# A change to a kernel

A Trainium2 kernel in Tile. Each change is traced through the code before it is run; then its result is given, and at the end why.

## The inputs

From the reference program:

~~~python
D_MODEL = 1024
BATCH = 1
SEQ = 512
DEPTH = 1
N_MIXERS = 2
NORM_EPS = 1e-6
ADA_STD = 0.5
MLA_HEADS = 8
Q_LORA = 256
KV_LORA = 256
QK_NOPE = 128
QK_ROPE = 64
V_HEAD = 128
ROPE_THETA = 10000.0
Q_BLOCK = 128
MLA_SCALE = (QK_NOPE + QK_ROPE) ** -0.5
MLA_IN_DIM = Q_LORA + KV_LORA + QK_ROPE
SSM_INNER = 2 * D_MODEL
SSM_HEAD_DIM = 64
SSM_HEADS = SSM_INNER // SSM_HEAD_DIM
SSM_GROUPS = 8
SSM_HPG = SSM_HEADS // SSM_GROUPS
SSM_STATE = 128
SSM_CONV = 4
SSM_CONV_DIM = SSM_INNER + 2 * SSM_GROUPS * SSM_STATE
SSM_IN_DIM = SSM_INNER + SSM_CONV_DIM + SSM_HEADS
SSM_CHUNK = 128
N_EXPERTS = 32
TOP_K = 4
EXPERT_FF = D_MODEL
SWIGLU_LIMIT = 7.0
SWIGLU_ALPHA = 1.702
MOE_BLOCK = 256
kernel_name = "hybrid_mla_ssd_moe_adaln"
~~~

The reference program's inputs, by name, type and shape:

~~~text
x: float32 [1, 512, 1024]
c: float32 [1, 1024]
positions: int32 [1, 512]
w_mod: float32 [1, 1024, 6144]
b_mod: float32 [1, 6144]
g_mix_norm: float32 [1, 1024]
g_ffn_norm: float32 [1, 1024]
mla_w_in: float32 [1, 1024, 576]
mla_g_q: float32 [1, 256]
mla_g_kv: float32 [1, 256]
mla_w_q_up: float32 [1, 256, 1536]
mla_w_kv_up: float32 [1, 256, 2048]
mla_w_out: float32 [1, 1024, 1024]
ssm_w_in: float32 [0, 1024, 6176]
ssm_conv_w: float32 [0, 4, 4096]
ssm_conv_b: float32 [0, 4096]
ssm_dt_bias: float32 [0, 32]
ssm_a_log: float32 [0, 32]
ssm_d: float32 [0, 32]
ssm_g_norm: float32 [0, 2048]
ssm_w_out: float32 [0, 2048, 1024]
moe_w_router: float32 [1, 1024, 32]
moe_b_router: float32 [1, 32]
moe_w_gate_up: float32 [1, 32, 1024, 2048]
moe_b_gate_up: float32 [1, 32, 2048]
moe_w_down: float32 [1, 32, 1024, 1024]
moe_b_down: float32 [1, 32, 1024]
g_final: float32 [1024]
~~~

## The kernel

This version passes the check below. Parts that the changes do not touch are left out, as marked.

~~~python
import math
from contextlib import ExitStack
import numpy as np
import concourse.bass as bass
import concourse.tile as tile
from concourse import mybir
from concourse._compat import with_exitstack
FT = mybir.dt.float32
FR = mybir.dt.float32r
BF = mybir.dt.bfloat16
I32 = mybir.dt.int32
U32 = mybir.dt.uint32
AF = mybir.ActivationFunctionType
OP = mybir.AluOpType
PSUM = bass.MemoryType.PSUM
DRAM = bass.MemoryType.DRAM
S, D, H = 512, 1024, 8
NT, KD = S // 128, D // 128
E, K, F = 32, 4, 1024
EPS = 1e-6
SCALE = 192 ** -0.5
# ... lines 22 to 28 stand in the diff
    c = np.zeros((128, NCONST), np.float32)
    p = np.arange(128)
    c[:, C_ID:C_ID + 128] = np.eye(128)
    c[:, C_MASK:C_MASK + 128] = np.where(p[:, None] >= p[None, :], 0.0, -1e30)
    c[:, C_TRI:C_TRI + 128] = p[:, None] < p[None, :]
    c[:, C_DUP:C_DUP + 128] = p[:, None] % 64 == p[None, :] % 64
    for b in range(4):
        sel = p[:, None] == 32 * b + p[None, :] % 32
        c[:, C_SELC + 128 * b:C_SELC + 128 * (b + 1)] = sel
        c[:, C_SELS + 128 * b:C_SELS + 128 * (b + 1)] = np.where(p[None, :] % 64 < 32, -1.0, 1.0) * sel
# ... lines 39 to 41 left out
def pieces(v, quanta):
    out = []
    for q in quanta:
        h = math.floor(v / 2.0 ** q) * 2.0 ** q
        out.append(h)
# ... lines 47 to 49 left out
def trunk(ctx, tc, a, out, dbg=None):
    nc = tc.nc
    V, A, PE, G, SY = nc.vector, nc.scalar, nc.tensor, nc.gpsimd, nc.sync
    dbg = dbg or {}
    pool = lambda st, name, bufs=1, **kw: st.enter_context(tc.tile_pool(name=name, bufs=bufs, **kw))
    const = pool(ctx, "const")
    ring = pool(ctx, "ring", RING1)
    dram = pool(ctx, "dram", space=DRAM)
    ctx.enter_context(tc.manual_schedule())
    def split(src, hi, lo):
        A.activation(hi, src, AF.Copy)
        V.tensor_tensor(lo, src, hi.bitcast(FT), OP.subtract)
    def mm3(ps, w, x, start, stop):
        PE.matmul(ps, w[0], x[0], start=start, stop=False)
        PE.matmul(ps, w[0], x[1], start=False, stop=False)
        PE.matmul(ps, w[1], x[0], start=False, stop=stop)
    def rsqrt(st, name, v):
        n = v.shape[1]
        y = st.tile([128, n], FT, name=name + "y")
        t = st.tile([128, n], FT, name=name + "t")
        V.tensor_scalar(y.bitcast(I32), v.bitcast(I32), 1, None, op0=OP.logical_shift_right)
        V.tensor_scalar(y.bitcast(I32), y.bitcast(I32), -1.0, float(0x5f3759df), op0=OP.mult, op1=OP.add)
        for i in range(4):
            V.tensor_tensor(t, y, y, OP.mult)
            V.scalar_tensor_tensor(t, t, -0.5, v, op0=OP.mult, op1=OP.mult)
# ... lines 75 to 81 stand in the diff
    brow = const.tile([128, E], FT, name="brow")
    G.dma_start(brow, a["rows"][:, 6144:6176].to_broadcast([128, E]))
    x1d, h2d, gt2d = dram.tile([S, D], FT, name="x1d"), dram.tile([S, D], FT, name="h2d"), dram.tile([1, D], FT, name="gt2d")
    accd = dram.tile([S + 128, D], FT, name="accd")
    ph1 = ExitStack()
    ab = ExitStack()
    abp = pool(ab, "abp", side="right")
    p1 = pool(ph1, "p1")
    w1 = pool(ph1, "w1", 2)
    q1 = pool(ph1, "q1", 2, space=PSUM)
    q1l = pool(ph1, "q1l", space=PSUM)
    SY.dma_start(cst, a["consts"][:, :512])
    ct = p1.tile([128, KD], FT, name="ct")
    G.dma_start(ct, a["ct"])
    xt = p1.tile([128, NT, D], FT, name="xt")
    for t in range(NT):
        SY.dma_start(xt[:, t], a["x"][t * 128:(t + 1) * 128])
    sel = p1.tile([128, NCONST - 512], FT, name="sel")
    G.dma_start(sel, a["consts"][:, 512:])
    pos = p1.tile([128, 128], I32, name="pos")
    for b in range(4):
        G.dma_start(pos[32 * b:32 * b + 32], a["positions"][:, 128 * b:128 * (b + 1)].to_broadcast([32, 128]))
    small = p1.tile([128, 28], FT, name="small")
    G.dma_start(small, a["small"])
    bT, gmix, gq, gkv = small[:, 0:16], small[:, 16:24], small[:, 24:26], small[:, 26:28]
    V.memset(ones, 1.0)
    V.tensor_copy(identb, ident)
    V.tensor_copy(maskb, cst[:, C_MASK:C_MASK + 128])
    A.activation(cond, ct, AF.Silu)
    def mod_load(g, k):
        w = ring.tile([128, 2048], FT, name="ring")
        SY.dma_start(w, a["w_mod"][k * 128:(k + 1) * 128, g * 2048:(g + 1) * 2048])
# ... lines 114 to 119 left out
    ss = p1.tile([128, NT], FT, name="ss")
    junk = p1.tile([128, D], FT, name="junk")
# ... lines 122 to 124 left out
    for t in range(NT):
        A.activation(junk, xt[:, t], AF.Square, accum_out=ss[:, t:t + 1])
    V.tensor_scalar(ss, ss, 1.0 / D, EPS, op0=OP.mult, op1=OP.add)
    rsqrt(p1, "rx", ss)
    xnT = p1.tile([128, KD, S], FT, name="xnT")
    for t in range(NT):
        if t % 2 == 0:
            mod_step(acc, mw[t // 2], t // 2)
        xn = w1.tile([128, D], FT, name="xn")
        V.tensor_scalar(xn, xt[:, t], ss[:, t:t + 1], None, op0=OP.mult)
        for g in range(2):
            pt = q1.tile([128, 4, 128], FT, name="pt")
            for k in range(4):
                PE.transpose(pt[:, k], xn[:, (4 * g + k) * 128:(4 * g + k + 1) * 128], ident)
            A.activation(xnT[:, 4 * g:4 * g + 4, t * 128:(t + 1) * 128], pt, AF.Copy)
    for k in range(2, KD):
        w = mod_load(0, k)
        mod_step(acc, w, k)
    for g in range(3):
        w = ring.tile([128, 2048], FT, name="ring")
        n = 3 if g < 2 else 2
        SY.dma_start(w[:, :n * 640].rearrange("p (k c) -> p k c", k=n),
                     a["w_in"][g * 384:g * 384 + n * 128].rearrange("(k p) c -> p k c", p=128))
        w_in += [w[:, i * 640:(i + 1) * 640] for i in range(n)]
    pm = p1.tile([128, 16], FT, name="pm")
    for g in range(4):
        pt = q1.tile([128, 4, 128], FT, name="pt")
        for k in range(4):
            PE.transpose(pt[:, k], acc[:, (4 * g + k) * 128:(4 * g + k + 1) * 128], ident)
        V.tensor_reduce(pm[:, 4 * g:4 * g + 4], pt, axis=mybir.AxisListType.X, op=OP.add)
    m0 = p1.tile([128, 16], FT, name="m0")
    V.tensor_tensor(m0, pm, bT, OP.add)
# ... lines 157 to 160 left out
    big = 4096.0 * 2.0 * math.pi
    cs = pieces(big, (8, 1, -6, -13, -20))
# ... lines 163 to 165 left out
    step = lambda f, *x, **kw: rot.append(lambda: f(*x, **kw))
    ts = lambda o, i, c0, c1, **kw: step(V.tensor_scalar, o, i, c0, c1, **kw)
    sub = lambda o, n, c: step(V.scalar_tensor_tensor, o, n, -c, r, op0=OP.mult, op1=OP.add)
    step(V.tensor_copy, r, pos)
    ts(r, r, sel[:, C_INVF - 512:C_INVF - 511], None, op0=OP.mult)
    ts(n1, r, 1.0 / big, MAGIC, op0=OP.mult, op1=OP.add)
    ts(n1, n1, MAGIC, None, op0=OP.subtract)
    for c in cs[:3]:
        sub(r, n1, c)
    sub(n2, n1, big - sum(cs[:3]))
    ts(n2, n2, 0.5 / math.pi, MAGIC, op0=OP.mult, op1=OP.add)
    ts(n2, n2, MAGIC, None, op0=OP.subtract)
    for n, c in ((n2, ds[0]), (n1, cs[3]), (n1, cs[4]), (n2, ds[1]), (n1, cs[5]), (n2, ds[2])):
        sub(r, n, c)
    ts(r, r, lim, -lim, op0=OP.min, op1=OP.max)
    ts(n1, r, -1.0, None, op0=OP.mult)
    step(V.tensor_tensor, n1, n1, r, OP.max)
    ts(n1, n1, -1.0, math.pi / 2, op0=OP.mult, op1=OP.add)
    step(A.activation, n2, r, AF.Sin)
    step(A.activation, n1, n1, AF.Sin)
    pl = [q1l.tile([128, S], FT, name=f"lat{m}") for m in range(5)]
    for k in range(KD):
        wH = w1.tile([128, 640], FR, name="wH")
        wL = w1.tile([128, 640], FR, name="wL")
        split(w_in[k], wH, wL)
        hf = w1.tile([128, S], FT, name="hf")
        hH = w1.tile([128, S], FR, name="hH")
        hL = w1.tile([128, S], FR, name="hL")
        V.tensor_scalar(hf, xnT[:, k], m0[:, 8 + k:9 + k], m0[:, k:k + 1], op0=OP.mult, op1=OP.add)
        split(hf, hH, hL)
        for m in range(5):
            c = slice(m * 128, (m + 1) * 128)
            mm3(pl[m], (wH[:, c], wL[:, c]), (hH, hL), k == 0, k == KD - 1)
        for f in rot[:4]:
            f()
        del rot[:4]
    CC = abp.tile([128, S], FT, name="CC")
    SS = abp.tile([128, S], FT, name="SS")
    for src, c, dst in ((n1, C_SELC, CC), (n2, C_SELS, SS)):
        pt = q1.tile([128, 4, 128], FT, name="pt")
        for b in range(4):
            PE.matmul(pt[:, b], sel[:, c - 512 + b * 128:c - 512 + (b + 1) * 128], src, start=True, stop=True)
        A.activation(dst, pt.rearrange("p a b -> p (a b)"), AF.Copy)
    latH = abp.tile([128, 4, S], FR, name="latH")
    latL = abp.tile([128, 4, S], FR, name="latL")
    sq = [p1.tile([128, S], FT, name=f"sq{m}") for m in range(4)]
    for m in (2, 3, 0, 1):
        A.activation(sq[m], pl[m], AF.Square)
        if m < 2:
            A.activation(latH[:, m], pl[m], AF.Copy, scale=gq[:, m:m + 1])
# ... lines 216 to 218 left out
    for i in (1, 0):
        pt = q1.tile([128, 4, 128], FT, name="pt")
        for t in range(NT):
            PE.transpose(pt[:, t], sq[2 * i + 1][:, t * 128:(t + 1) * 128], ident)
        V.tensor_reduce(rl[:, 4 * i:4 * i + 4], pt, axis=mybir.AxisListType.X, op=OP.add)
        V.scalar_tensor_tensor(latL[:, i], pl[i], gq[:, i:i + 1], latH[:, i].bitcast(FT), op0=OP.mult, op1=OP.subtract)
    V.tensor_scalar(rl, rl, 1.0 / 256, EPS, op0=OP.mult, op1=OP.add)
    rsqrt(p1, "rl", rl)
    sq_scale = abp.tile([128, NT], FT, name="sq_scale")
    V.tensor_scalar(sq_scale, rl[:, 0:4], SCALE, None, op0=OP.mult)
    kr = p1.tile([128, S], FT, name="kr")
    V.tensor_tensor(kr[0:64], pl[4][0:64], CC[0:64], OP.mult)
    V.tensor_tensor(kr[64:128], pl[4][64:128], SS[64:128], OP.mult)
    pb = q1.tile([128, 4, 128], FT, name="pt")
    for t in range(NT):
        PE.matmul(pb[:, t], rl[:, 4 + t:5 + t].to_broadcast([128, 128]), ident, start=True, stop=True)
    rb = w1.tile([128, S], FT, name="rb")
    A.activation(rb, pb.rearrange("p a b -> p (a b)"), AF.Copy)
    for m in range(2, 4):
        ln = w1.tile([128, S], FT, name="ln")
        V.scalar_tensor_tensor(ln, pl[m], gkv[:, m - 2:m - 1], rb, op0=OP.mult, op1=OP.mult)
        split(ln, latH[:, m], latL[:, m])
    pk = q1.tile([128, 4, 128], FT, name="pt").rearrange("p a b -> p (a b)")
    PE.matmul(pk, cst[:, C_DUP:C_DUP + 128], kr, start=True, stop=True)
    krH = abp.tile([128, S], FR, name="krH")
    krL = abp.tile([128, S], FR, name="krL")
    split(pk, krH, krL)
    if "latH" in dbg:
        SY.dma_start(dbg["latH"], latH.bitcast(FT))
        SY.dma_start(dbg["latL"], latL.bitcast(FT))
        SY.dma_start(dbg["krH"], krH.bitcast(FT))
        SY.dma_start(dbg["krL"], krL.bitcast(FT))
        SY.dma_start(dbg["rl"], rl)
        SY.dma_start(dbg["CC"], CC)
        SY.dma_start(dbg["SS"], SS)
    ph1.close()
    hd = ExitStack()
    op_ = ExitStack()
    opool = pool(op_, "opool")
    p2 = pool(hd, "p2")
    w2 = pool(hd, "w2", 2)
    qS = pool(hd, "qS", 3, space=PSUM)
    qP = pool(hd, "qP", 2, space=PSUM)
    qT_ = pool(hd, "qT", 2, space=PSUM)
    qO = pool(hd, "qO", 1, space=PSUM)
    oH = opool.tile([128, H, S], FR, name="oH")
    oL = opool.tile([128, H, S], FR, name="oL")
    pT = [[p2.tile([128, 1408], FR, name=f"pT{i}{j}") for j in range(2)] for i in range(2)]
    for i in range(2):
        for j in range(2):
            V.memset(pT[i][j][:, 896:1024].bitcast(U32), 0)
    zero = oL[:, 6:8].rearrange("p a b -> p (a b)").bitcast(FT)
    V.memset(zero, 0.0)
    for t in range(NT + 1):
        G.dma_start(accd[t * 128:(t + 1) * 128], zero)
# ... lines 274 to 278 left out
    def load_up(p):
        raw = ring.tile([128, 2, 1024], FT, name="ring")
        SY.dma_start(raw, a["up"][p].rearrange("(k p) c -> p k c", p=128))
        wH = p2.tile([128, 2, 1024], FR, name="upH")
        wL = p2.tile([128, 2, 1024], FR, name="upL")
        for c in (slice(QR, KN), slice(QN, QR), slice(KN, VV), slice(VV, 1024)):
            split(raw[:, :, c], wH[:, :, c], wL[:, :, c])
        up[p] = (wH, wL)
    def project(ps, p, c, m):
        wH, wL = up[p]
        for k in range(2):
            mm3(ps, (wH[:, k, c:c + 128], wL[:, k, c:c + 128]), (latH[:, m + k], latL[:, m + k]), k == 0, k == 1)
    def rope_q(p):
        po = qP.tile([128, S], FT, name="prod")
        project(po, p, QR, 0)
        t1 = p2.tile([128, S], FT, name="t1")
        V.tensor_tensor(t1, po, CC, OP.mult)
        pw = qP.tile([128, S], FT, name="prod")
        project(pw, p, QW, 0)
        t2 = p2.tile([128, S], FT, name="t2")
        V.tensor_tensor(t2, pw, SS, OP.mult)
        V.tensor_tensor(t1, t1, t2, OP.add)
        qrS[p] = (p2.tile([128, S], FR, name="qrH"), p2.tile([128, S], FR, name="qrL"))
        split(t1, *qrS[p])
    def values(p):
        wH, wL = up[p]
        vS[p] = (p2.tile([128, NT, 256], FR, name="vH"), p2.tile([128, NT, 256], FR, name="vL"))
        for g in range(2):
            ps = qP.tile([128, 2, 256], FT, name="prod")
            for j in range(2):
                t = slice((2 * g + j) * 128, (2 * g + j + 1) * 128)
                for k in range(2):
                    mm3(ps[:, j], (latH[:, 2 + k, t], latL[:, 2 + k, t]), (wH[:, k, VV:], wL[:, k, VV:]), k == 0, k == 1)
            split(ps, vS[p][0][:, 2 * g:2 * g + 2], vS[p][1][:, 2 * g:2 * g + 2])
    def queries_keys(h):
        p, j = divmod(h, 2)
        qk = []
        for c, m, n in ((QN, 0, "q"), (KN, 2, "k")):
            ps = qP.tile([128, S], FT, name="prod")
            project(ps, p, c + 128 * j, m)
            x = (w2.tile([128, S], FR, name=n + "H"), w2.tile([128, S], FR, name=n + "L"))
            split(ps, *x)
            qk.append(x)
        hs[h] = qk
    PB, RS = {}, {}
    def scores(h):
        p, j = divmod(h, 2)
        (qH, qL), (kH, kL) = hs[h]
        r = slice(64 * j, 64 * j + 64)
        qrH, qrL = qrS[p]
        pb = w2.tile([128, 1280], FT, name="pb")
        mx = w2.tile([128, 3, NT], FT, name="mx")
        PB[h] = pb
        for i in range(NT):
            b = slice(i * 128, i * 128 + 128)
            n, m = NS[i], (i + 1) * 128
            ps = qS.tile([128, S], FT, name="s")
            mm3(ps[:, :n], (qH[:, b], qL[:, b]), (kH[:, :n], kL[:, :n]), True, False)
            mm3(ps[:, :n], (qrH[r, b], qrL[r, b]), (krH[r, :n], krL[r, :n]), False, False)
            PE.matmul(ps[:, b], identb, maskb, start=False, stop=True)
            V.tensor_reduce(mx[:, 0, i:i + 1], ps[:, :m], axis=mybir.AxisListType.X, op=OP.max)
            V.scalar_tensor_tensor(mx[:, 1, i:i + 1], mx[:, 0, i:i + 1], -1.0, sq_scale[:, i:i + 1], op0=OP.mult, op1=OP.mult)
            A.activation(pb[:, PB_AT[i]:PB_AT[i] + m], ps[:, :m], AF.Exp, bias=mx[:, 1, i:i + 1], scale=sq_scale[:, i:i + 1],
                         accum_out=mx[:, 2, i:i + 1])
        RS[h] = mx
    def normalise(h):
        mx, pb = RS[h], PB[h]
        V.reciprocal(mx[:, 2], mx[:, 2])
        for i in range(NT):
            m = (i + 1) * 128
            b = slice(PB_AT[i], PB_AT[i] + m)
            V.tensor_scalar(pb[:, b], pb[:, b], mx[:, 2, i:i + 1], None, op0=OP.mult)
    def turn(h):
        pb, (tH, tL) = PB[h], pT[h % 2]
        for g in ((0,), (1,), (3, 2)):
            ps = qT_.tile([128, S], FT, name="pt")
            n = 0
            for j in g:
                for i in range(j, NT):
                    PE.transpose(ps[:, n:n + 128], pb[:, PB_AT[i] + j * 128:PB_AT[i] + (j + 1) * 128], ident)
                    n += 128
            c = PT_AT[g[0]]
            split(ps[:, :n], tH[:, c:c + n], tL[:, c:c + n])
    def mix(h):
        p, j = divmod(h, 2)
        (vH, vL), (tH, tL) = vS[p], pT[h % 2]
        ps = qO.tile([128, S], FT, name="o")
        d = slice(128 * j, 128 * j + 128)
        for kb, q0, c in ((0, 0, 0), (1, 128, 512), (2, 256, 1152), (3, 256, 896)):
            n = S - q0
            mm3(ps[:, q0:], (vH[:, kb, d], vL[:, kb, d]), (tH[:, c:c + n], tL[:, c:c + n]), kb == 0, kb == 3)
        split(ps, oH[:, h], oL[:, h])
    macc = {}
    modr = {}
    def mod_part(i):
        g, k = 1 + i // KD, i % KD
# ... lines 375 to 390 stand in the diff
    scores(0)
    values(0)
    for h in range(H):
        if h + 1 < H:
            if h % 2:
                load_up((h + 1) // 2)
                rope_q((h + 1) // 2)
            normalise(h)
            queries_keys(h + 1)
            turn(h)
# ... lines 401 to 407 stand in the diff
                values((h + 1) // 2)
        else:
            normalise(h)
            mod_part(2 * h)
# ... lines 412 to 605 stand in the diff
    nring = [0]
    def chunk():
        i = nring[0] % (RING1 + RING2)
        nring[0] += 1
        return ring.tile([128, 2048], FT, name="ring") if i < RING1 else ring2.tile([128, 2048], FT, name="ring2")
    bt = m4.tile([64, 2 * F + D], FR, name="bt")
    for src, c0, n in ((a["b_gu"], 0, 2 * F), (a["b_dn"], 2 * F, D)):
        raw = chunk()
        SY.dma_start(raw[0:32, :n], src)
        A.activation(bt[0:32, c0:c0 + n], raw[0:32, :n], AF.Copy)
# ... lines 616 to 623 stand in the diff
        xT[b] = (m4.tile([128, KD, 128], FR, name="xH"), m4.tile([128, KD, 128], FR, name="xL"))
        for g in range(2):
            pt = qt5.tile([128, 4, 128], FT, name="pt")
            for k in range(4):
                PE.transpose(pt[:, k], rowtok[b][:, (4 * g + k) * 128:(4 * g + k + 1) * 128], ident)
            split(pt, xT[b][0][:, 4 * g:4 * g + 4], xT[b][1][:, 4 * g:4 * g + 4])
    def bias(ps, b, cols):
        for i, c in enumerate(cols):
            PE.matmul(ps[:, i], selx[:, b:b + 1].to_broadcast([64, 128]), bt[:, c:c + 512], start=True, stop=False)
    def load(kind, j, src):
        raw = chunk()
        if kind < 2:
            w = src("w_gu")[2 * j * 128:(2 * j + 2) * 128].rearrange("(k p) (s h c) -> p k s h c", k=2, s=2, h=2)
            for k in range(2):
                SY.dma_start(raw[:, k * 1024:(k + 1) * 1024].rearrange("p (s c) -> p s c", s=2), w[:, k, :, kind])
        else:
            r0 = (4 * (kind - 2) + 2 * j) * 128
            SY.dma_start(raw.rearrange("p (k c) -> p k c", k=2),
# ... lines 642 to 648 stand in the diff
        n = (4, 4, 2, 2)[kind]
        if j == 0 and kind < 3:
            ps_of[b, kind] = q5.tile([128, 2, 512], FT, name=("ga", "gb", "dn")[kind])
            bias(ps_of[b, kind], b, (512 * kind if kind < 2 else 2 * F, F + 512 * kind if kind < 2 else 2 * F + 512))
        ps = ps_of[b, min(kind, 2)]
        for k in range(2):
            kk = 2 * j + k
            x = xT[b] if kind < 2 else aT[b, kind - 2]
            end = j == n - 1 and k == 1 and kind != 2
            for xx, ww, last in ((x[0], w[0], False), (x[0], w[1], False), (x[1], w[0], end)):
                for i in range(2):
                    PE.matmul(ps[:, i], xx[:, kk], ww[:, k, i], start=False, stop=last)
    ps_of, gl, pts = {}, {}, {}
    def act1(b, half):
        ps = ps_of[b, half]
        g = m4.tile([128, 512], FT, name="g")
        u = m4.tile([128, 512], FT, name="u")
        V.tensor_scalar(g, ps[:, 0], 7.0, None, op0=OP.min)
        A.activation(g, g, AF.Silu, scale=1.702)
        V.tensor_scalar(u, ps[:, 1], 7.0, -7.0, op0=OP.min, op1=OP.max)
# ... lines 669 to 671 left out
        V.scalar_tensor_tensor(g, u, 1.0, g, op0=OP.add, op1=OP.mult)
    def act3(b, half):
        g, u = gl[b, half]
        pt = qt5.tile([128, 4, 128], FT, name="pt")
        for k in range(4):
            PE.transpose(pt[:, k], g[:, k * 128:(k + 1) * 128], ident)
        pts[b, half] = pt
    def act4(b, half):
        pt = pts[b, half]
        h, l = m4.tile([128, 4, 128], FR, name=f"aH{half}"), m4.tile([128, 4, 128], FR, name=f"aL{half}")
        A.activation(h, pt, AF.Copy, scale=1.0 / 1.702)
        V.scalar_tensor_tensor(l, pt, 1.0 / 1.702, h.bitcast(FT), op0=OP.mult, op1=OP.subtract)
        aT[b, half] = (h, l)
    def put(b):
        y = g4.tile([128, D], FT, name="y")
        A.activation(y, ps_of[b, 2].rearrange("p a b -> p (a b)"), AF.Copy, scale=gates[:, b:b + 1])
        G.indirect_dma_start(out=accd, out_offset=bass.IndirectOffsetOnAxis(ap=to[:, b:b + 1], axis=0),
                             in_=y, in_offset=None, compute_op=OP.add)
    def run(slots, src, after, ahead=AHEAD):
# ... lines 691 to 693 left out
                b, kind, j = slots[i]
                ws[i] = parts(load(kind, j, src(b)))
        for i in range(ahead):
            prepare(i)
        for i, (b, kind, j) in enumerate(slots):
            product(b, kind, j, ws.pop(i))
            todo = after(b, kind, j)
            for f in todo[0]:
                f()
# ... lines 703 to 708 stand in the diff
        if at == (0, 0) and b and b < NEXP:
            then += [lambda: act3(b - 1, 1), lambda: act4(b - 1, 1)]
        if at == (0, 3):
            first += [lambda: act1(b, 0)]
            then += [lambda: act2(b, 0)]
        if at == (1, 0):
            if b:
                first += [lambda: put(b - 1)]
            then += [lambda: act3(b, 0), lambda: act4(b, 0)]
        if at == (0, 1) and b + 1 < NEXP:
            then += [lambda: gather(b + 1)]
        if at == (1, 3):
            first += [lambda: act1(b, 1)]
            if b + 1 < NEXP:
                first += [lambda: turn_x(b + 1)]
            then += [lambda: act2(b, 1)]
        if at == (2, 1) and b == NEXP - 1:
# ... lines 726 to 731 stand in the diff
        slots += [(b, 0, j) for j in range(4)]
        if b:
            slots += [(b - 1, 3, j) for j in range(2)]
        slots += [(b, 1, j) for j in range(4)] + [(b, 2, j) for j in range(2)]
# ... lines 736 to 748 stand in the diff
                first, then = [lambda: act1(b, 0)], [lambda: act2(b, 0)]
            if (kind, j) == (1, 0):
                then = [lambda: act3(b, 0), lambda: act4(b, 0)]
            if (kind, j) == (1, 3):
                first, then = [lambda: act1(b, 1)], [lambda: act2(b, 1)]
            if (kind, j) == (2, 1):
                then = [lambda: act3(b, 1), lambda: act4(b, 1)]
            return first, then
        run([(b, 0, j) for j in range(4)] + [(b, 1, j) for j in range(4)] + [(b, 2, j) for j in range(2)]
            + [(b, 3, j) for j in range(2)], lambda b: e, after)
        put(b)
    conds = ExitStack()
    for j in range(NX - 1):
        conds.enter_context(tc.If(nx > j))
        extra(j)
    conds.close()
    mo.close()
    fs = ExitStack()
    f1 = pool(fs, "f1", 1)
    f2 = pool(fs, "f2", NT)
    gt = f1.tile([128, D], FT, name="gt")
    SY.dma_start(gt, gt2d.to_broadcast([128, D]))
    gf = f1.tile([128, D], FT, name="gf")
    SY.dma_start(gf, a["rows"][:, 5120:6144].to_broadcast([128, D]))
    sf = f1.tile([128, NT], FT, name="sf")
    xs = []
    for t in range(NT):
        tok = slice(t * 128, (t + 1) * 128)
        xx = f2.tile([128, D], FT, name="xx")
        yy = f2.tile([128, D], FT, name="yy")
        xs.append(xx)
        SY.dma_start(yy, accd[tok])
        SY.dma_start(xx, x1d[tok])
        V.tensor_tensor(yy, yy, gt, OP.mult)
        V.tensor_tensor(xx, xx, yy, OP.add)
        A.activation(yy, xx, AF.Square, accum_out=sf[:, t:t + 1])
    V.tensor_scalar(sf, sf, 1.0 / D, EPS, op0=OP.mult, op1=OP.add)
    rsqrt(f1, "rf", sf)
    for t in range(NT):
        V.scalar_tensor_tensor(xs[t], xs[t], sf[:, t:t + 1], gf, op0=OP.mult, op1=OP.mult)
        SY.dma_start(out[t * 128:(t + 1) * 128], xs[t])
    fs.close()
def layout(i):
# ... lines 792 to 796 left out
    flat = lambda v: v.reshape(256, 4, -1)
    up = np.concatenate([
        flat(q[..., :128]), flat(q[..., 128:]),
        flat(np.concatenate([q[..., 160:], q[..., 128:160]], -1)),
        flat(kv[..., :128]), flat(kv[..., 128:])], -1)
    small = np.concatenate([cols(f("b_mod")[0, :2048]), cols(f("g_mix_norm")[0]), cols(f("mla_g_q")[0]),
                            cols(f("mla_g_kv")[0])], 1)
    return {
# ... lines 805 to 807 left out
        "up": up.transpose(1, 0, 2), "w_out": f("mla_w_out")[0],
        "rows": np.concatenate([f("b_mod")[0, 2048:], f("g_ffn_norm")[0], f("g_final"), f("moe_b_router")[0]])[None],
# ... lines 810 to 812 left out
def kernel(**inputs):
# ... lines 814 to 821 left out
    out = nc.dram_tensor("out_0", (S, D), FT, kind="ExternalOutput").ap()
# ... lines 823 to 825 left out
    return r.results[0]["out_0"].reshape(1, S, D)
~~~

## The check

Each version is built for the chip and then run in the instruction-level simulator with its race detector on. The run must end, and the outputs must be finite and agree with the reference within bounds. A version can fail by a data race, a semaphore race, a deadlock, NaN or inf, wrong values, a read of memory that it has not written, or a refusal by the build. The simulator fills memory that was never written with NaN and refuses most reads of bytes that still belong to an earlier tile. Tile gives a tile its slot at its first write; tiles of one tag take their slots in the order in which the code first writes them, while other ready work may be reordered; a deadlock over slots is found when the kernel is built.

## Change 1, to the kernel above

~~~diff
--- before.py
+++ after.py
@@ -22,7 +22,7 @@
 MAGIC = 12582912.0
 NB = E + 16
 NEXP = E
-RING1, RING2, NSPL, AHEAD = 6, 4, 4, 3
+RING1, RING2, NH, NL, AHEAD = 6, 4, 4, 3, 3
 C_ID, C_MASK, C_TRI, C_DUP, C_SELC, C_SELS, C_INVF = 0, 128, 256, 384, 512, 1024, 1536
 NCONST = 1544
 def constants():
@@ -75,7 +75,7 @@
             V.scalar_tensor_tensor(v if i == 3 else y, t, 1.5, y, op0=OP.add, op1=OP.mult)
     cst = const.tile([128, 512], FT, name="cst")
     ident = cst[:, C_ID:C_ID + 128]
-    ones = const.tile([128, 128], FT, name="ones")
+    ones = const.tile([128, 1], FT, name="ones")
     identb = const.tile([128, 128], BF, name="identb")
     maskb = const.tile([128, 128], BF, name="maskb")
     cond = const.tile([128, KD], FT, name="cond")
@@ -375,16 +375,18 @@
         if k == 0:
             macc[g] = abp.tile([128, 2048], FT, name="macc")
         mod_step(macc[g], mod_load(g, k), k)
-    def mod_rows(g, ps_pool, sb_pool):
-        for i in range(2):
-            row = sb_pool.tile([128, D], FT, name=f"modr{g}{i}")
-            modr[2 * (g - 1) + i] = row
-            G.dma_start(row, a["rows"][:, (2 * g + i - 2) * D:(2 * g + i - 1) * D].to_broadcast([128, D]))
-            for n in range(2):
-                c = slice(n * 512, (n + 1) * 512)
-                ps = ps_pool.tile([128, 512], FT, name="prod" if ps_pool is qP else "y")
-                PE.matmul(ps, ones, macc[g][:, i * D + n * 512:i * D + (n + 1) * 512], start=True, stop=True)
-                V.tensor_tensor(row[:, c], ps, row[:, c], OP.add)
+    def mod_row(i):
+        row = opool.tile([128, D], FT, name=f"modr{i}") if i < 3 else [p2.tile([128, 512], FT, name=n) for n in ("t1", "t2")]
+        for n in range(2):
+            c = slice(n * 512, (n + 1) * 512)
+            r = row[:, c] if i < 3 else row[n]
+            G.dma_start(r, a["rows"][:, i * D + n * 512:i * D + (n + 1) * 512].to_broadcast([128, 512]))
+            ps = qP.tile([128, 512], FT, name="prod")
+            PE.matmul(ps, ones.to_broadcast([128, 128]), macc[1 + i // 2][:, i % 2 * D + n * 512:i % 2 * D + (n + 1) * 512], start=True, stop=True)
+            V.tensor_tensor(r, ps, r, OP.add)
+            if i == 3:
+                SY.dma_start(gt2d[:, c], r[0:1])
+        modr[i] = row
     load_up(0)
     rope_q(0)
     queries_keys(0)
@@ -401,7 +403,8 @@
             scores(h + 1)
             mix(h)
             if h == 4:
-                mod_rows(1, qP, opool)
+                mod_row(0)
+                mod_row(1)
             mod_part(2 * h)
             mod_part(2 * h + 1)
             if h % 2:
@@ -412,194 +415,233 @@
             turn(h)
             mod_part(2 * h + 1)
             mix(h)
+            mod_row(2)
+            mod_row(3)
     if "oH" in dbg:
         SY.dma_start(dbg["oH"], oH.bitcast(FT))
         SY.dma_start(dbg["oL"], oL.bitcast(FT))
     hd.close()
     ab.close()
+    again = dict(reuse_waits="tile")
+    r4s = ExitStack()
+    r4 = pool(r4s, "r4", side="right", **again)
     p3s = ExitStack()
-    p3 = pool(p3s, "p3")
-    w3 = pool(p3s, "w3", 2)
-    q3y = pool(p3s, "q3y", 2, space=PSUM)
-    q3t = pool(p3s, "q3t", 3, space=PSUM)
-    q3l = pool(p3s, "q3l", 1, space=PSUM)
+    p3 = pool(p3s, "p3", **again)
+    w3 = pool(p3s, "w3", 2, **again)
+    q3y = pool(p3s, "q3y", 2, space=PSUM, **again)
+    q3t = pool(p3s, "q3t", 2, space=PSUM, **again)
+    q3l = pool(p3s, "q3l", 1, space=PSUM, **again)
+    tl = lambda name, *s, dt=FT: r4.tile([128, *s], dt, name=name)
+    bc = lambda x, *s: x.to_broadcast([128, *s])
+    AX = mybir.AxisListType.X
+    NP = NT * K
     wr = p3.tile([128, KD, E], FT, name="wr")
     G.dma_start(wr, a["w_router"].rearrange("(k p) e -> p k e", p=128))
-    woH = p3.tile([128, KD, D], FR, name="woH")
-    woL = p3.tile([128, KD, D], FR, name="woL")
-    for g in range(4):
-        raw = ring.tile([128, 2, D], FT, name="ring")
-        SY.dma_start(raw, a["w_out"][g * 256:(g + 1) * 256].rearrange("(k p) c -> p k c", p=128))
-        for j in range(2):
-            split(raw[:, j], woH[:, 2 * g + j], woL[:, 2 * g + j])
-    mod_rows(2, q3y, p3)
-    A2, gt2 = modr[2], modr[3]
     g2 = p3.tile([128, D], FT, name="g2")
     G.dma_start(g2, a["rows"][:, 4096:5120].to_broadcast([128, D]))
-    V.scalar_tensor_tensor(A2, A2, 1.0, g2, op0=OP.add, op1=OP.mult)
-    G.dma_start(gt2d, gt2[0:1])
-    lg = const.tile([128, NT, E], FT, name="lg")
-    m8 = const.tile([128, NT, 8], FT, name="m8")
-    i8 = const.tile([128, NT, 8], U32, name="i8")
-    for t in range(NT):
-        tok = slice(t * 128, (t + 1) * 128)
-        xr = w3.tile([128, D], FT, name="xr")
-        SY.dma_start(xr, a["x"][tok])
-        y = q3y.tile([128, 2, 512], FT, name="y")
-        for k in range(KD):
-            for n in range(2):
-                c = slice(n * 512, (n + 1) * 512)
-                mm3(y[:, n], (oH[:, k, tok], oL[:, k, tok]), (woH[:, k, c], woL[:, k, c]), k == 0, k == KD - 1)
-        x1 = w3.tile([128, D], FT, name="x1")
-        V.tensor_tensor(x1, y.rearrange("p a b -> p (a b)"), modr[0], OP.mult)
-        V.tensor_tensor(x1, x1, xr, OP.add)
-        SY.dma_start(x1d[tok], x1)
-        s2 = w3.tile([128, 1], FT, name="s2")
-        A.activation(xr, x1, AF.Square, accum_out=s2)
-        V.tensor_scalar(s2, s2, 1.0 / D, EPS, op0=OP.mult, op1=OP.add)
-        rsqrt(w3, "r2", s2)
-        V.scalar_tensor_tensor(x1, x1, s2, A2, op0=OP.mult, op1=OP.mult)
-        V.tensor_tensor(x1, x1, modr[1], OP.add)
-        SY.dma_start(h2d[tok], x1)
-        hT = w3.tile([128, KD, 128], FT, name="hT")
-        for g in range(2):
-            pt = q3t.tile([128, 4, 128], FT, name="pt")
-            for k in range(4):
-                PE.transpose(pt[:, k], x1[:, (4 * g + k) * 128:(4 * g + k + 1) * 128], ident)
-            A.activation(hT[:, 4 * g:4 * g + 4], pt, AF.Copy)
-        pl = q3l.tile([128, E], FT, name="pl")
-        for k in range(KD):
-            PE.matmul(pl, hT[:, k], wr[:, k], start=k == 0, stop=k == KD - 1)
-        V.tensor_tensor(lg[:, t], pl, brow, OP.add)
-        V.max(m8[:, t], lg[:, t])
-        V.max_index(i8[:, t], m8[:, t], lg[:, t])
-    p3s.close()
-    op_.close()
-    r4s = ExitStack()
-    r4 = pool(r4s, "r4", side="right")
-    q4 = pool(r4s, "q4", 1, space=PSUM)
-    NP = NT * K
-    tl = lambda name, *s, dt=FT: r4.tile([128, *s], dt, name=name)
-    bc = lambda x, *s: x.to_broadcast([128, *s])
     iota = tl("iota", 128)
     G.iota(iota, pattern=[[1, 128]], base=0, channel_multiplier=0, allow_small_or_imprecise_dtypes=True)
     tokid = tl("tokid", NT, K)
     G.iota(tokid, pattern=[[128, NT], [0, K]], base=-512, channel_multiplier=1, allow_small_or_imprecise_dtypes=True)
     pid = tl("pid", 1)
     G.iota(pid, pattern=[[0, 1]], base=512, channel_multiplier=1, allow_small_or_imprecise_dtypes=True)
-    ex = tl("ex", NT, K)
-    V.tensor_copy(ex, i8[:, :, :K])
-    exf = ex.rearrange("p t k -> p (t k)")
-    oh = tl("oh", NP, E)
-    V.tensor_tensor(oh, bc(exf[:, :, None], NP, E), bc(iota[:, None, :E], NP, E), OP.is_equal)
-    picked = tl("picked", NT, E, dt=BF)
-    with nc.allow_low_precision("zeros and ones"):
-        V.tensor_reduce(picked, oh.rearrange("p (t k) e -> p t e k", k=K), axis=mybir.AxisListType.X, op=OP.add)
+    woH = p3.tile([128, KD, D], FR, name="woH")
+    woL = p3.tile([128, KD, D], FR, name="woL")
+    xr = {}
+    def load_x(t):
+        xr[t] = w3.tile([128, D], FT, name="xr")
+        SY.dma_start(xr[t], a["x"][t * 128:(t + 1) * 128])
+    for g in range(4):
+        raw = ring.tile([128, 2, D], FT, name="ring")
+        SY.dma_start(raw, a["w_out"][g * 256:(g + 1) * 256].rearrange("(k p) c -> p k c", p=128))
+        for j in range(2):
+            split(raw[:, j], woH[:, 2 * g + j], woL[:, 2 * g + j])
+    load_x(0)
+    load_x(1)
     tri = tl("tri", 128, dt=BF)
     V.tensor_copy(tri, cst[:, C_TRI:C_TRI + 128])
     oneb = tl("oneb", 128, dt=BF)
     V.memset(oneb, 1.0)
-    pc = q4.tile([128, NT + 1, E], FT, name="pc")
-    for t in range(NT):
+    ys, hx = {}, {}
+    def out_proj(t):
+        tok = slice(t * 128, (t + 1) * 128)
+        y = q3y.tile([128, 2, 512], FT, name="y")
+        for k in range(KD):
+            for xx, ww in ((oH, woH), (oH, woL), (oL, woH)):
+                for n in range(2):
+                    PE.matmul(y[:, n], xx[:, k, tok], ww[:, k, n * 512:(n + 1) * 512], start=k == 0 and xx is oH and ww is woH,
+                              stop=k == KD - 1 and xx is oL)
+        ys[t] = y
+    def residual(t):
+        tok = slice(t * 128, (t + 1) * 128)
+        x1 = w3.tile([128, D], FT, name="x1")
+        V.tensor_tensor(x1, ys[t].rearrange("p a b -> p (a b)"), modr[0], OP.mult)
+        V.tensor_tensor(x1, x1, xr[t], OP.add)
+        SY.dma_start(x1d[tok], x1)
+        s2 = w3.tile([128, 1], FT, name="s2")
+        A.activation(ys[t].rearrange("p a b -> p (a b)"), x1, AF.Square, accum_out=s2)
+        V.tensor_scalar(s2, s2, 1.0 / D, EPS, op0=OP.mult, op1=OP.add)
+        rsqrt(w3, "r2", s2)
+        h = xr[t]
+        V.scalar_tensor_tensor(h, x1, s2, modr[2], op0=OP.mult, op1=OP.mult)
+        V.tensor_tensor(h, h, modr[1], OP.add)
+        SY.dma_start(h2d[tok], h)
+        hx[t] = h
+        if t + 2 < NT:
+            load_x(t + 2)
+    lgs = tl("lgs", NT, E)
+    m8 = tl("m8", NT, 8)
+    i8 = tl("i8", NT, 8, dt=U32)
+    ex = tl("ex", NT, K)
+    oh = tl("oh", NT, K, E)
+    picked = tl("picked", NT, E, dt=BF)
+    gate = tl("gate", NT, K)
+    gs = tl("gs", NT, 2)
+    sl = tl("sl", NT, K)
+    val = tl("val", NT, K)
+    pm = q3l.tile([128, 512], FT, name="misc")
+    tab = q3l.tile([128, 2, E], FT, name="tab")
+    def logits(t):
+        hT = w3.tile([128, KD, 128], FT, name="hT", bufs=1)
+        for g in range(2):
+            pt = q3t.tile([128, 4, 128], FT, name="pt")
+            for k in range(4):
+                PE.transpose(pt[:, k], hx[t][:, (4 * g + k) * 128:(4 * g + k + 1) * 128], ident)
+            A.activation(hT[:, 4 * g:4 * g + 4], pt, AF.Copy)
+        pl = q3t.tile([128, 4, 128], FT, name="pt")
+        for k in range(KD):
+            PE.matmul(pl[:32, 0], wr[:, k], hT[:, k], start=k == 0, stop=k == KD - 1)
+        lt = w3.tile([32, 128], FT, name="lt", bufs=1)
+        A.activation(lt, pl[:32, 0], AF.Copy)
+        PE.transpose(pm[:, 32 * t:32 * t + 32], lt, ident[:32, :32])
+    def choose(t):
+        V.tensor_tensor(lgs[:, t], pm[:, 32 * t:32 * t + 32], brow, OP.add)
+        V.max(m8[:, t], lgs[:, t])
+        V.max_index(i8[:, t], m8[:, t], lgs[:, t])
+        V.tensor_copy(ex[:, t], i8[:, t, :K])
+        V.tensor_tensor(oh[:, t], bc(ex[:, t, :, None], K, E), bc(iota[:, None, :E], K, E), OP.is_equal)
+        with nc.allow_low_precision("zeros and ones"):
+            V.tensor_reduce(picked[:, t], oh[:, t].rearrange("p k e -> p e k"), axis=AX, op=OP.add)
+        pos = pm[:, 256 + 32 * t:288 + 32 * t]
         for u in range(t):
-            PE.matmul(pc[:, t], oneb, picked[:, u], start=u == 0, stop=False)
-        PE.matmul(pc[:, t], tri, picked[:, t], start=t == 0, stop=True)
-    for t in range(NT):
-        PE.matmul(pc[:, NT], oneb, picked[:, t], start=t == 0, stop=t == NT - 1)
-    gate = tl("gate", NT, K)
-    V.tensor_tensor(gate, m8[:, :, :K], bc(m8[:, :, 0:1], NT, K), OP.subtract)
-    A.activation(gate, gate, AF.Exp)
-    gs = tl("gs", NT)
-    V.tensor_reduce(gs, gate, axis=mybir.AxisListType.X, op=OP.add)
-    V.reciprocal(gs, gs)
-    V.tensor_tensor(gate, gate, bc(gs[:, :, None], NT, K), OP.mult)
-    gatef = gate.rearrange("p t k -> p (t k)")
-    cnt = tl("cnt", E)
-    V.tensor_copy(cnt, pc[:, NT])
-    ne = tl("ne", E)
-    V.tensor_scalar(ne, cnt, 128.0, None, op0=OP.is_gt)
-    for m in (256.0, 384.0):
-        V.scalar_tensor_tensor(ne, cnt, m, ne, op0=OP.is_gt, op1=OP.add)
-    cu = [tl("cu0", E), tl("cu1", E)]
-    V.tensor_copy(cu[0], ne)
-    for i, d in enumerate((1, 2, 4, 8, 16)):
-        s, o = cu[i % 2], cu[(i + 1) % 2]
-        V.tensor_copy(o[:, :d], s[:, :d])
-        V.tensor_tensor(o[:, d:], s[:, d:], s[:, :E - d], OP.add)
-    incl = cu[1]
-    excl = tl("excl", E)
-    V.tensor_tensor(excl, incl, ne, OP.subtract)
-    pv = tl("pv", NT, E)
-    V.scalar_tensor_tensor(pv, bc(excl[:, None, :], NT, E), 1024.0, pc[:, :NT], op0=OP.mult, op1=OP.add)
-    big = tl("big", NP, E)
-    V.tensor_tensor(big.rearrange("p (t k) e -> p t k e", k=K), oh.rearrange("p (t k) e -> p t k e", k=K),
-                    bc(pv[:, :, None, :], NT, K, E), OP.mult)
-    sl = tl("sl", NP)
-    V.tensor_reduce(sl, big, axis=mybir.AxisListType.X, op=OP.add)
-    eb = tl("eb", NP)
-    V.tensor_scalar(eb, sl, 1.0 / 1024, -0.5 + 1.0 / 4096, op0=OP.mult, op1=OP.add)
-    V.tensor_scalar(eb, eb, MAGIC, MAGIC, op0=OP.add, op1=OP.subtract)
-    V.scalar_tensor_tensor(sl, eb, -1024.0, sl, op0=OP.mult, op1=OP.add)
-    jj = tl("jj", NP)
-    V.tensor_scalar(jj, sl, 127.5, None, op0=OP.is_gt)
-    col = tl("col", NP)
-    V.scalar_tensor_tensor(eb, eb, 31.0, exf, op0=OP.add, op1=OP.subtract)
-    n0 = tl("n0", NP)
-    V.tensor_copy(n0, jj)
-    for m in (255.5, 383.5):
-        V.scalar_tensor_tensor(jj, sl, m, jj, op0=OP.is_gt, op1=OP.add)
-    V.tensor_tensor(eb, eb, jj, OP.add)
-    V.tensor_tensor(eb, eb, n0, OP.mult)
-    V.tensor_tensor(col, eb, exf, OP.add)
-    V.scalar_tensor_tensor(sl, jj, -128.0, sl, op0=OP.mult, op1=OP.add)
-    ohc = tl("ohc", 3, NP, NB)
-    V.tensor_tensor(ohc[:, 2], bc(col[:, :, None], NP, NB), bc(iota[:, None, :NB], NP, NB), OP.is_equal)
-    val = tl("val", NP)
-    V.tensor_tensor(val, tokid.rearrange("p t k -> p (t k)"), sl, OP.subtract)
-    for i, x in enumerate((val, gatef)):
-        V.tensor_tensor(ohc[:, i], ohc[:, 2], bc(x[:, :, None], NP, NB), OP.mult)
-    pt = q4.tile([128, 2, NB], FT, name="pt")
-    for j in range(NP):
-        if j % 4 == 0:
-            ohs = r4.tile([128, 4, 128], FT, name="ohs", bufs=2)
-            V.tensor_tensor(ohs, bc(sl[:, j:j + 4, None], 4, 128), bc(iota[:, None, :], 4, 128), OP.is_equal)
-        PE.matmul(pt, ohs[:, j % 4], ohc[:, 0:2, j], start=j == 0, stop=j == NP - 1)
+            PE.matmul(pos, oneb, picked[:, u], start=u == 0, stop=False)
+        PE.matmul(pos, tri, picked[:, t], start=t == 0, stop=True)
+        V.tensor_scalar(gs[:, t, 0:1], m8[:, t, 0:1], -1.0, None, op0=OP.mult)
+        A.activation(gate[:, t], m8[:, t, :K], AF.Exp, bias=gs[:, t, 0:1], accum_out=gs[:, t, 1:2])
+        V.reciprocal(gs[:, t, 1:2], gs[:, t, 1:2])
+        V.tensor_scalar(gate[:, t], gate[:, t], gs[:, t, 1:2], None, op0=OP.mult)
+        mine = r4.tile([128, K, E], FT, name="mine", bufs=2)
+        V.tensor_tensor(mine, oh[:, t], bc(pos[:, None, :], K, E), OP.mult)
+        V.tensor_reduce(sl[:, t], mine, axis=AX, op=OP.add)
+    def place(t):
+        ohs = r4.tile([128, K, 128], FT, name="ohs", bufs=2)
+        V.tensor_tensor(ohs, bc(sl[:, t, :, None], K, 128), bc(iota[:, None, :], K, 128), OP.is_equal)
+        V.tensor_tensor(val[:, t], tokid[:, t], sl[:, t], OP.subtract)
+        ohc = r4.tile([128, 2, K, E], FT, name="ohc", bufs=2)
+        for i, x in enumerate((val, gate)):
+            V.tensor_tensor(ohc[:, i], oh[:, t], bc(x[:, t, :, None], K, E), OP.mult)
+        for k in range(K):
+            PE.matmul(tab, ohs[:, k], ohc[:, :, k], start=t == 0 and k == 0, stop=t == NT - 1 and k == K - 1)
+    out_proj(0)
+    V.scalar_tensor_tensor(modr[2], modr[2], 1.0, g2, op0=OP.add, op1=OP.mult)
+    residual(0)
+    for t in range(1, NT):
+        out_proj(t)
+        logits(t - 1)
+        residual(t)
+        choose(t - 1)
+        if t > 1:
+            place(t - 2)
+    logits(NT - 1)
+    place(NT - 2)
+    choose(NT - 1)
+    place(NT - 1)
     gates = const.tile([128, NB], FT, name="gates")
     to = const.tile([128, NB], I32, name="to")
     fr = const.tile([128, NB], I32, name="fr")
-    V.tensor_scalar(to, pt[:, 0], pid[:, 0:1], None, op0=OP.add)
-    V.tensor_scalar(fr, to, 511.0, None, op0=OP.min)
-    A.activation(gates, pt[:, 1], AF.Copy)
-    NX = NB - E
-    x0, x1_ = tl("x0", NX, E), tl("x1", NX, E)
-    it = bc(iota[:, :NX, None], NX, E)
-    V.tensor_tensor(x0, bc(excl[:, None, :], NX, E), it, OP.is_le)
-    V.tensor_tensor(x1_, bc(incl[:, None, :], NX, E), it, OP.is_gt)
-    V.tensor_tensor(x0, x0, x1_, OP.mult)
-    V.tensor_tensor(x0, x0, bc(iota[:, None, :E], NX, E), OP.mult)
-    xef = tl("xef", NX)
-    V.tensor_reduce(xef, x0, axis=mybir.AxisListType.X, op=OP.add)
-    xe = const.tile([128, NX + 1], I32, name="xe")
-    V.tensor_copy(xe[:, :NX], xef)
-    V.tensor_copy(xe[:, NX:], incl[:, E - 1:])
-    selx = const.tile([64, E + NX], FR, name="selx")
+    V.tensor_scalar(fr[:, :E], tab[:, 0], pid[:, 0:1], 511.0, op0=OP.add, op1=OP.min)
+    V.tensor_scalar(to[:, :E], tab[:, 0], pid[:, 0:1], None, op0=OP.add)
+    A.activation(gates[:, :E], tab[:, 1], AF.Copy)
+    selx = const.tile([64, E + 16], FR, name="selx")
     V.tensor_copy(selx[0:32, :E], cst[0:32, :E])
     V.tensor_copy(selx[32:64, :E], cst[0:32, :E])
-    V.tensor_scalar(selx[0:32, E:], xef[0:32], pid[0:32, 0:1], -512.0, op0=OP.subtract, op1=OP.is_equal)
-    V.tensor_copy(selx[32:64, E:], selx[0:32, E:].bitcast(FT))
-    if "x1" in dbg:
-        SY.dma_start(dbg["lg"], lg)
-        SY.dma_start(dbg["gates"], gates)
-        SY.dma_start(dbg["to"], to)
-        SY.dma_start(dbg["fr"], fr)
-        SY.dma_start(dbg["xe"], xe)
-        SY.dma_start(dbg["selx"], selx.bitcast(FT))
-    r4s.close()
+    p3s.close()
+    op_.close()
+    NX = NB - E
+    xe = const.tile([128, NX + 1], I32, name="xe")
+    late = []
+    def rest_of_routing(new_psum):
+        r6 = pool(r4s, "r6", side="right", **again)
+        f32 = lambda n, *s: r6.tile([128, *s], FT, name=n)
+        do = late.append
+        op = lambda f, *x, **kw: do(lambda: f(*x, **kw))
+        tt = lambda o, x, y, o_: op(V.tensor_tensor, o, x, y, o_)
+        ts = lambda o, x, c0, c1, **kw: op(V.tensor_scalar, o, x, c0, c1, **kw)
+        st = lambda o, x, c, y, o0, o1: op(V.scalar_tensor_tensor, o, x, c, y, op0=o0, op1=o1)
+        flat = lambda x: x.rearrange("p t k -> p (t k)")
+        cnt, ne, cu0, cu1, excl = (f32(n, E) for n in ("cnt", "ne", "cu0", "cu1", "excl"))
+        jj, n0, eb, s2 = (f32(n, NP) for n in ("jj", "n0", "eb", "sl2"))
+        def count():
+            p = new_psum()
+            for t in range(NT):
+                PE.matmul(p[:, 0, :E], oneb, picked[:, t], start=t == 0, stop=t == NT - 1)
+            V.tensor_copy(cnt, p[:, 0, :E])
+        do(count)
+        ts(ne, cnt, 128.0, None, op0=OP.is_gt)
+        for m in (256.0, 384.0):
+            st(ne, cnt, m, ne, OP.is_gt, OP.add)
+        op(V.tensor_copy, cu0, ne)
+        cu = (cu0, cu1)
+        for i, d in enumerate((1, 2, 4, 8, 16)):
+            s, o = cu[i % 2], cu[(i + 1) % 2]
+            op(V.tensor_copy, o[:, :d], s[:, :d])
+            tt(o[:, d:], s[:, d:], s[:, :E - d], OP.add)
+        incl = cu1
+        tt(excl, incl, ne, OP.subtract)
+        for t in range(NT):
+            mine = r4.tile([128, K, E], FT, name="mine", bufs=2)
+            tt(mine, oh[:, t], bc(excl[:, None, :], K, E), OP.mult)
+            op(V.tensor_reduce, eb[:, t * K:(t + 1) * K], mine, axis=AX, op=OP.add)
+        s1 = flat(sl)
+        ts(jj, s1, 127.5, None, op0=OP.is_gt)
+        ts(n0, jj, 100.0, -101.0, op0=OP.mult, op1=OP.add)
+        for m in (255.5, 383.5):
+            st(jj, s1, m, jj, OP.is_gt, OP.add)
+        tt(eb, eb, jj, OP.add)
+        tt(eb, eb, n0, OP.add)
+        st(s2, jj, -128.0, s1, OP.mult, OP.add)
+        tt(flat(val), flat(tokid), s2, OP.subtract)
+        ohx = f32("ohx", 3, NP, NX)
+        tt(ohx[:, 2], bc(eb[:, :, None], NP, NX), bc(iota[:, None, :NX], NP, NX), OP.is_equal)
+        for i, x in enumerate((val, gate)):
+            tt(ohx[:, i], ohx[:, 2], bc(flat(x)[:, :, None], NP, NX), OP.mult)
+        def table():
+            p = new_psum()[:, 0, :2 * NX].rearrange("p (a x) -> p a x", a=2)
+            for j in range(NP):
+                if j % K == 0:
+                    ohs = r4.tile([128, K, 128], FT, name="ohs", bufs=2)
+                    V.tensor_tensor(ohs, bc(s2[:, j:j + K, None], K, 128), bc(iota[:, None, :], K, 128), OP.is_equal)
+                PE.matmul(p, ohs[:, j % K], ohx[:, 0:2, j], start=j == 0, stop=j == NP - 1)
+            V.tensor_scalar(fr[:, E:], p[:, 0], pid[:, 0:1], 511.0, op0=OP.add, op1=OP.min)
+            V.tensor_scalar(to[:, E:], p[:, 0], pid[:, 0:1], None, op0=OP.add)
+            V.tensor_copy(gates[:, E:], p[:, 1])
+        do(table)
+        x0, x1 = f32("x0", NX, E), f32("x1", NX, E)
+        it = bc(iota[:, :NX, None], NX, E)
+        tt(x0, bc(excl[:, None, :], NX, E), it, OP.is_le)
+        tt(x1, bc(incl[:, None, :], NX, E), it, OP.is_gt)
+        tt(x0, x0, x1, OP.mult)
+        tt(x0, x0, bc(iota[:, None, :E], NX, E), OP.mult)
+        xef = f32("xef", NX)
+        op(V.tensor_reduce, xef, x0, axis=AX, op=OP.add)
+        op(V.tensor_copy, xe[:, :NX], xef)
+        op(V.tensor_copy, xe[:, NX:], incl[:, E - 1:])
+        ts(selx[0:32, E:], xef[0:32], pid[0:32, 0:1], -512.0, op0=OP.subtract, op1=OP.is_equal)
+        op(V.tensor_copy, selx[32:64, E:], selx[0:32, E:].bitcast(FT))
     mo = ExitStack()
-    again = dict(reuse_waits="tile")
     m4 = pool(mo, "m4", **again)
     ring2 = pool(mo, "ring2", RING2, **again)
-    spl = pool(mo, "spl", NSPL, **again)
+    spl = pool(mo, "spl", **again)
     g4 = pool(mo, "g4", 2, **again)
     q5 = pool(mo, "q5", 1, space=PSUM, **again)
     qt5 = pool(mo, "qt5", 2, space=PSUM, **again)
@@ -616,8 +658,9 @@
         V.tensor_tensor(bt[32:64, c0:c0 + n], raw[0:32, :n], bt[0:32, c0:c0 + n].bitcast(FT), OP.subtract)
     xT, aT = {}, {}
     rowtok = {}
+    gx = [None, None]
     def gather(b):
-        rowtok[b] = g4.tile([128, D], FT, name="xg")
+        rowtok[b] = g4.tile([128, D], FT, name="xg") if b < E else gx[b % 2]
         G.indirect_dma_start(out=rowtok[b], out_offset=None, in_=h2d,
                              in_offset=bass.IndirectOffsetOnAxis(ap=fr[:, b:b + 1], axis=0))
     def turn_x(b):
@@ -642,7 +685,7 @@
                          src("w_dn")[r0:r0 + 256].rearrange("(k p) c -> p k c", k=2))
         return raw
     def parts(raw):
-        w = [spl.tile([128, 2048], FR, name=n) for n in ("wH", "wL")]
+        w = [spl.tile([128, 2048], FR, name=n, bufs=c) for n, c in (("wH", NH), ("wL", NL))]
         split(raw, *w)
         return [x.rearrange("p (k s c) -> p k s c", k=2, s=2) for x in w]
     def product(b, kind, j, w):
@@ -703,6 +746,10 @@
             prepare(i + ahead)
             for f in todo[1]:
                 f()
+            if late and i > 3:
+                for f in late[:3]:
+                    f()
+                del late[:3]
     def after(b, kind, j):
         first, then = [], []
         at = (kind, j)
@@ -726,6 +773,7 @@
             then += [lambda: act3(b, 1), lambda: act4(b, 1)]
         return first, then
     gather(0)
+    rest_of_routing(lambda: qt5.tile([128, 4, 128], FT, name="pt"))
     turn_x(0)
     slots = []
     for b in range(NEXP):
@@ -736,13 +784,19 @@
     slots += [(NEXP - 1, 3, j) for j in range(2)]
     run(slots, lambda b: lambda n: a[n][b], after)
     put(NEXP - 1)
+    for f in late:
+        f()
+    r4s.close()
+    gx[:] = [g4.tile([128, D], FT, name="xg") for _ in range(2)]
+    gather(E)
     nx = nc.values_load(xe[0:1, NX:NX + 1], min_val=0, max_val=NX)
     def extra(j):
         b = E + j
         r = nc.values_load(xe[0:1, j:j + 1], engines=[mybir.EngineType.SP], min_val=0, max_val=E - 1)
         e = lambda n: a[n][bass.ds(r, 1)].rearrange("o k c -> (o k) c")
-        gather(b)
         turn_x(b)
+        if j + 2 < NX:
+            gather(b + 1)
         def after(b, kind, j):
             first, then = [], []
             if (kind, j) == (0, 3):
~~~

### Trace

1. Hunks in order.
- `NSPL` becomes `NH, NL = 4, 3`, the slots of `wH` and `wL`.
- `ones` shrinks to [128,1] and is broadcast as a stationary operand.
- `mod_row(i)`: rows 0 to 2 go to `opool`, row 3 goes into `p2` tags `t1`/`t2`, and `gt2d` is stored there.
- Rows 0 and 1 are made at h=4, rows 2 and 3 after the last `mix`.
- Phase 3 and routing are interleaved per tile: pools with `again`, PSUM `q3y` x2, `q3t` x2, `misc`, `tab`. The overflow routing is deferred into `late`.
- `gather` uses `gx[b % 2]` for b ≥ 32.
- `parts` takes per-tag `bufs`.
- `run` drains three `late` items per slot for i > 3.
- `rest_of_routing` is traced before `turn_x(0)`, with PSUM from `qt5` tag `pt`.
- `gx` is allocated, `gather(E)` moves out of the `If`, and `gather(b + 1)` runs inside it.

2. `mod_row`. `macc` has one tag in `abp` (bufs 1). `mod_part(i)` has g = 1 + i // 8, so `macc[2]` is first written at i=8, which is h=4. `mod_row(0)` and `mod_row(1)` read `macc[1]` before `mod_part(8)` in that trip, so the slot frees. Rows 2 and 3 read `macc[1 + 1]` after `mod_part(15)`. Columns `i * D` for i = 0..3 equal the old `(2g + i - 2) * D`. `t1`/`t2` were last read in `rope_q(3)`, so their slots are free. A broadcast stationary operand already appears as `rl[:, 4 + t:5 + t].to_broadcast`, and here it holds 1.0 everywhere, so the column sum is the same.

3. Phase 3 PSUM. `y` is 2 banks x 2, `pt` is 1 x 2, and `misc` and `tab` take 1 each: 8 of 8 banks. Each `logits` takes three `pt` tiles, and each is read by an `A.activation` before the third needs a slot.

4. Slots of `xr` (bufs 2). `load_x(2)` is traced inside `residual(0)` and needs the slot of `xr[0]`. That tile is now `hx[0]`, read by the transposes of `logits(0)`, which are traced later.
- SY order: x0, x1, `x1d[0]`, `h2d[0]`, load x2, `x1d[1]`.
- The load waits on PE transposes that need `h` from V in `residual(0)`, `out_proj(1)`, and nothing behind it on SY.
- `out_proj(1)` uses the second `y` slot, and `out_proj(2)` needs `ys[0]`, freed by the Square in `residual(0)`.
- At t=1, `load_x(3)` waits on `logits(1)`, which follows `out_proj(2)` and the `pos` matmul of `choose(0)`. The V work of `choose(0)` follows `residual(1)`, which needs no `x1d`/`h2d` store.
- `x1` for t=2 needs slot 0, whose store `x1d[0]` stands before load x2. For t=3 it needs `x1d[1]`, behind load x2 but before load x3.
No cycle closes, provided the builder assigns the slot from a reader traced later. Whether `manual_schedule` does so, the Trainium skill does not say.

5. Does sharing `pm` corrupt a group? The Trainium skill, "PSUM — Partial Sum Buffer", states that a first matmul clears the written bits of the whole bank on its quadrants, not the data. PE order is transpose into columns 32t, then the `pos` group u = 0..t, contiguous on PE, with `start` on its first matmul. No transpose falls inside a group. Logits in columns 0:128 and `pos` in 256:384 keep their data, and one tile gives bank-level ordering. `tab` has its own bank and one group of 16 matmuls. The `pl[:32, 0]` result [E, tokens] is transposed back to [128, 32] with `ident[:32, :32]`, which is a legal shape.

6. Main table. `sl` is the position within the expert. For sl ≥ 128, `ohs` is all zero, so the pick adds nothing. For sl < 128, `val = tokid - sl`, and adding `pid` = 512 + p with p = sl gives the token. Empty rows give 512 + p, inside the 640 rows of `accd`, and `fr` clamps to 511. V and A both read `tab`, serialised as one tile.

7. Overflow table. `n0` = 100·jj − 101 is −1 for jj = 1 and −101 for jj = 0. So `eb` = excl + jj − 1 for overflow picks (excl=2, sl=300: jj=2, column 3, s2=44), and it is negative for the rest, matching no `iota`. `val` is rewritten after the last `place`. The four `mine` tiles are created early but written and then reduced in order, so two slots suffice. `late` holds about 50 items, drained at 3 per slot over slots 4 to about 20, long before `xe`, `selx[:, E:]` and `fr[:, E:]` are read.

8. `pt` slots in `late`. `count` and `table` each write a tile and read it within the item. `act3` and `act4` are always paired in `then`, so no held tile blocks a slot. The last `selx` copy writes FR from V, as before.

9. Pools and space. `r6` opens on the right above `r4` and both close in `r4s.close()`, while `mo` is on the left. The MoE phase gives up one 8 KiB `wL` slot. It now carries `r4` (ohs 4, ohc 2, oh 2, mine 1, plus about 2.5 KiB) and `r6` (ohx 3, x0/x1 4, plus about 1 KiB), a net growth near 12 KiB. Known left-side users are ring 48, ring2 32, spl 56, g4 16, bt 12, xH/xL 8, aH/aL 8, g/u 4 and const about 4, which is 188 KiB. Adding 20 gives about 208 KiB, near the limit.
- `r4` bytes: iota 512, tokid 64, pid 32, tri 256, oneb 256, lgs 512, m8 128, i8 128, ex 64, oh 2048, picked 256, gate 64, gs 32, sl 64, val 64, mine 1024, ohs 4096, ohc 2048, totalling 11648.
- `r6` bytes: 640 + 256 + 3072 + 4096 + 64 = 8128.
- const bytes: cst 2048, ones 32, identb/maskb 512, cond 32, brow 128, gates/to/fr 576, selx 192, xe 96 = 3616.
- The total is 184·1024 + 3616 + 11648 + 8128 = 211808, against about 208 KiB = 212992. It fits by roughly 1 KiB.
Phase 3 holds ring 48, opool 44, p3 about 69, w3 about 21, r4 11.4 and const 3.5, about 197 KiB.

10. `NL = 3` with `AHEAD = 3`. `prepare(i + ahead)` follows `product(i)`, which has released its `wL`, so three live tiles fit. The head of `prepare` is left out.

11. `gx`. `gather(32)` writes `gx[0]` outside the `If`. `extra(0)` reads it and writes `gx[1]`, and `extra(1)` reads `gx[1]` and rewrites `gx[0]`. The last `extra` is j=14 (b=46), gathered at j=13 (15 < 16). At j=14 nothing is gathered. Unused columns of `fr` hold min(512 + p, 511) = 511, which is in bounds. `gx[1]` is first written inside the `If`, and its slot was released after `turn_x(31)`. With nx = 0 it is never read.

12. No certain fault appears. The riskiest new access is `load_x(t + 2)` taking the slot of `hx[t]` before its reader is traced, closed by the transposes in `logits(t)` depending on nothing behind it on SY. The margin of roughly 1 KiB and the first write of `gx[1]` inside the `If` rank next. The forecast is a pass.

Verdict before the run: it passes the check (chance of passing: 57 in 100).

### Result

The version passed the check.

## Why change 1 passed

A near version deadlocked:

~~~text
DeadlockException: Deadlock detected!
Tile xg_12111 (needed by I-12084, BassTileConditionalBlock from kernel.py::815) is waiting for a slot of tag 'xg' (without tag= or offset=, a tile's tag is its name) of pool 'g4' (bufs=2); all of that tag's slots are held by xg_11517, xg_11812.
If the tiles on a line above must be live at the same time, raise bufs= for their tag or give some of them another tag.
  line 874, in kernel: with tile.TileContext(nc) as tc:
~~~

From that version to this one:

~~~diff
--- before.py
+++ after.py
@@ -659,6 +659,7 @@
     xT, aT = {}, {}
     rowtok = {}
+    gx = [None, None]
     def gather(b):
-        rowtok[b] = g4.tile([128, D], FT, name="xg")
+        rowtok[b] = g4.tile([128, D], FT, name="xg") if b < E else gx[b % 2]
         G.indirect_dma_start(out=rowtok[b], out_offset=None, in_=h2d,
                              in_offset=bass.IndirectOffsetOnAxis(ap=fr[:, b:b + 1], axis=0))
@@ -762,5 +763,5 @@
                 first += [lambda: put(b - 1)]
             then += [lambda: act3(b, 0), lambda: act4(b, 0)]
-        if at == (0, 1):
+        if at == (0, 1) and b + 1 < NEXP:
             then += [lambda: gather(b + 1)]
         if at == (1, 3):
@@ -787,4 +788,6 @@
         f()
     r4s.close()
+    gx[:] = [g4.tile([128, D], FT, name="xg") for _ in range(2)]
+    gather(E)
     nx = nc.values_load(xe[0:1, NX:NX + 1], min_val=0, max_val=NX)
     def extra(j):
~~~

The weakest place was tag `xg` of pool `g4` (bufs=2), once the gather for the next block is prefetched across the nested `tc.If(nx > j)` blocks. The near version took a new `g4.tile(..., name="xg")` for every `gather(b)`, and without the guard `b + 1 < NEXP` it gathered block 32 at b = 31. That tile is written outside the first `If` and read by `turn_x(b)` inside it.

The build's message shows the clash: the conditional block needs a slot of `xg` for xg_12111 while xg_11517 and xg_11812 hold both. The message does not name their blocks. Likely they are the tile for block 32 and prefetched tiles made by `gather(b + 1)` under the `If`, each written in one block and read in a nested one. The kernel before the change allocated `xg` under `If` too, but `gather(b)` stood directly before `turn_x(b)` in the same block.

The passing version creates exactly two tiles before `conds`, `gx[:] = [g4.tile(...) for _ in range(2)]`, and `else gx[b % 2]` reuses them for every b ≥ 32, so no further `xg` tile is created inside a condition. The guard keeps `gather(32)` out of the loop, where `gx` still holds `None`, and `gather(E)` fills `gx[0]` after tiles 30 and 31 have had their last reads.

On a chip. No chip run of this version is shown, and a pass in the simulator leaves that open.

The trace in hindsight. Step 11 decided it. Its "released after `turn_x(31)`" is likely right for `gx[1]`, but it never asked what a new tile per gather would cost. Step 7's "about 50 items ... to about 20" is loose: `late` holds 45, drained over slots 4 to 18. Step 9's "x0/x1 4, plus about 1" and its byte sums recount correctly (11648, 8128, 211808). The result settles three doubts: the `xr` slot taken by `load_x(t + 2)`, the SBUF fit, and the first write of `gx[1]` under `If`. Step 4 rested on assumed builder behaviour, step 9 on an approximate limit, and step 10 on the left-out head of `prepare`.

To carry over. When a prefetch is written in one `tc.If` block and read in a nested one, count the tiles of that tag first written inside the conditions plus those still held at entry, and compare the count with `bufs`. Check whether the code reuses tiles created before the first `If` or creates one per trip.
